# A change to a kernel

A Trainium2 kernel in raw Bass. Each change is traced through the code before it is run; then its result is given, and at the end why.

## The inputs

From the reference program:

~~~python
D_MODEL = 1024
BATCH = 1
SEQ = 1024
DEPTH = 1
DEC_BATCH = 8
DEC_SEQ = 16
PAST_LEN = 256
CHUNK = 64
QBLOCK = 128
HEAD_DIM = 64
N_HEADS = D_MODEL // HEAD_DIM
GROUP_HEADS = N_HEADS // 4
SB_HEADS = GROUP_HEADS
SWA_HEADS = GROUP_HEADS
SWA_KV_HEADS = max(1, SWA_HEADS // 2)
SWA_GROUP = SWA_HEADS // SWA_KV_HEADS
WINDOW = 128
DIFF_HEADS = GROUP_HEADS
DIFF_QK_DIM = HEAD_DIM // 2
FOX_HEADS = GROUP_HEADS
D_FF = 4 * D_MODEL
PLE_DIM = 256
NUM_BUCKETS = 32
MAX_DISTANCE = 128
T5_HEADS = SWA_HEADS + DIFF_HEADS
RMS_EPS = 1e-6
NEG_INF = -1e30
IN_WIDTHS = ((SB_HEADS * HEAD_DIM,) * 3
             + (SWA_HEADS * HEAD_DIM, SWA_KV_HEADS * HEAD_DIM, SWA_KV_HEADS * HEAD_DIM)
             + (DIFF_HEADS * HEAD_DIM,) * 3
             + (FOX_HEADS * HEAD_DIM,) * 3
             + (FOX_HEADS,))
D_IN = sum(IN_WIDTHS)
kernel_name = "hybrid_streaming_encoder_step"
_drawn_inputs = setup_inputs
def setup_inputs(seed: int = 0) -> dict:
    key = jax.random.key(seed)
    ks = jax.random.split(key, 26)
    nrm = lambda k, shape, sc: jax.random.normal(k, shape, jnp.float32) * sc
    wk = min(WINDOW, PAST_LEN)
    return {
        "x_prompt": nrm(ks[0], (BATCH, SEQ, D_MODEL), 1.0),
        "x_sample": nrm(ks[1], (DEC_BATCH, DEC_SEQ, D_MODEL), 1.0),
        "cache_a_kv": nrm(ks[2], (DEPTH, DEC_BATCH, PAST_LEN, 2, SB_HEADS, HEAD_DIM), 1.0),
        "cache_b_kv": nrm(ks[3], (DEPTH, DEC_BATCH, wk, 2, SWA_KV_HEADS, HEAD_DIM), 1.0),
        "cache_c_kv": nrm(ks[4], (DEPTH, DEC_BATCH, PAST_LEN, 2, DIFF_HEADS, HEAD_DIM), 1.0),
        "cache_d_kv": nrm(ks[5], (DEPTH, DEC_BATCH, PAST_LEN, 2, FOX_HEADS, HEAD_DIM), 1.0),
        "cache_d_logf": jax.nn.log_sigmoid(2.0 + nrm(ks[6], (DEPTH, DEC_BATCH, PAST_LEN, FOX_HEADS), 0.5)),
        "p_prompt": nrm(ks[7], (DEPTH, BATCH, SEQ, PLE_DIM), 1.0),
        "p_sample": nrm(ks[8], (DEPTH, DEC_BATCH, DEC_SEQ, PLE_DIM), 1.0),
        "g_attn": 1.0 + nrm(ks[9], (DEPTH, D_MODEL), 0.05),
        "w_in": nrm(ks[10], (DEPTH, D_MODEL, D_IN), D_MODEL ** -0.5),
        "b_f": 2.0 + nrm(ks[11], (DEPTH, FOX_HEADS), 0.1),
        "swa_sinks": nrm(ks[12], (DEPTH, SWA_HEADS), 0.5),
        "lam_q": nrm(ks[13], (DEPTH, 2, DIFF_QK_DIM), 0.1),
        "lam_k": nrm(ks[14], (DEPTH, 2, DIFF_QK_DIM), 0.1),
        "diff_gain": 1.0 + nrm(ks[15], (DEPTH, HEAD_DIM), 0.05),
        "rel_bias": nrm(ks[16], (NUM_BUCKETS, T5_HEADS), 0.1),
        "w_out": nrm(ks[17], (DEPTH, D_MODEL, D_MODEL), D_MODEL ** -0.5),
        "g_mlp": 1.0 + nrm(ks[18], (DEPTH, D_MODEL), 0.05),
        "w_up": nrm(ks[19], (DEPTH, D_MODEL, D_FF), D_MODEL ** -0.5),
        "w_down": nrm(ks[20], (DEPTH, D_FF, D_MODEL), D_FF ** -0.5),
        "w_ple_gate": nrm(ks[21], (DEPTH, D_MODEL, D_MODEL), D_MODEL ** -0.5),
        "w_ple_proj": nrm(ks[22], (DEPTH, PLE_DIM, D_MODEL), PLE_DIM ** -0.5),
        "g_final": 1.0 + nrm(ks[23], (D_MODEL,), 0.05),
    }
def setup_inputs(seed=0):
    import zlib
    import numpy as np
    out = dict(_drawn_inputs(seed))
    spreads = {}
    factors = {'cache_d_logf': 6.569, 'swa_sinks': 8.0, 'lam_q': 3.683, 'lam_k': 6.49, 'diff_gain': 3.221}
    for name, (base, spread) in spreads.items():
        noise = np.random.default_rng([zlib.crc32(name.encode()), seed]).standard_normal(out[name].shape)
        drawn = base * np.exp(spread * noise) if base else spread * noise
        out[name] = __import__('jax').numpy.asarray(drawn.astype(out[name].dtype))
    for name, factor in factors.items():
        out[name] = (out[name] * factor).astype(out[name].dtype)
    return out
~~~

## The kernel

This version passes the check below. Parts that the changes do not touch are left out, as marked.

~~~python
from contextlib import ExitStack
import concourse.bass as bass
from concourse import mybir
F32 = mybir.dt.float32
F32R = mybir.dt.float32r
ALU = mybir.AluOpType
ACT = mybir.ActivationFunctionType
AX = mybir.AxisListType
P = 128
D = 1024
SEQ = 1024
DEC_B, DEC_S, PAST = 8, 16, 256
TILES = (SEQ + DEC_B * DEC_S) // P
SAMPLE = TILES - 1
KD = D // P
# ... lines 16 to 34 left out
V_COL = {"A": 0, "B": 256, "C": 384, "D": 640}
GROUPS = "ABCD"
HALF = {"A": HD, "B": HD, "C": HD // 2, "D": HD}
SCALE = {g: HALF[g] ** -0.5 for g in GROUPS}
DF_COL = 2816
def encoder(nc, i, o):
    with ExitStack() as ctx:
# ... lines 42 to 46 left out
        k2 = {g: [nc.dram_tensor(f"k_turned_{g}_{n}", ((1 if g == "B" else 2) * P, TILES * P), F32).ap() for n in PARTS] for g in GROUPS}
        kc2 = {g: [nc.dram_tensor(f"k_cache_turned_{g}_{n}", ((1 if g == "B" else 2) * P, DEC_B * (P if g == "B" else PAST)), F32).ap()
                   for n in PARTS] for g in GROUPS}
        heads = nc.dram_tensor("head_rows", (TILES * P, D), F32).ap()
# ... lines 51 to 102 left out
        with ExitStack() as mem:
# ... lines 104 to 108 left out
            xr = sb("x_rows", [P, 2, D])
            xn = sb("x_normed", [P, 2, D])
            gB = sb("g_attn_rows", [P, D])
# ... lines 112 to 162 left out
            PIECES = {"A": (("k", 0, 256), ("q", 0, 0), ("k", 1, 384), ("q", 1, 128)),
                      "B": (("k", 0, 256), ("q", 0, 0), ("q", 1, 128))}
            PIECES["C"] = PIECES["D"] = PIECES["A"]
# ... lines 166 to 169 left out
            for m, (blk, g, kind, pair, col, n) in enumerate(QK):
                if kind == "k":
                    loads_here = {"A": 2, "B": 2, "C": 2, "D": 2}[g]
                    if n < loads_here:
                        CACHE_LOADS.append((g, loads_here * pair + n))
                        TURNS[m] += [("c", len(CACHE_LOADS) - 1, x) for x in range(1 if g == "B" else 2)]
                    own = (((7, 8),) if g == "B" else ((0, 1, 2, 3), (4, 5, 6, 7), (8,)))
# ... lines 177 to 189 left out
            with nc.Block() as block:
                @block.sync
                def _(sp):
# ... lines 193 to 204 left out
                    def cache_load(x):
                        g, y = CACHE_LOADS[x]
                        w = P if g == "B" else 2 * P
# ... lines 208 to 260 left out
                def _(pool):
# ... lines 262 to 265 left out
                    def k_rows_out(x):
                        _, u = TURN_LIST[x]
                        f = u[1]
                        if u[0] == "k" and x + 1 == k_turned(f):
# ... lines 270 to 272 left out
                            if g == "B":
# ... lines 274 to 393 left out
                def _(dve):
                    def scale(t):
                        dve.wait_ge(sq, t + 1)
                        nc.vector.tensor_scalar(ms[:, t:t + 1], ss[:, t:t + 1], 1.0 / D, EPS, ALU.mult, ALU.add).then_inc(ms_d, 1)
# ... lines 398 to 595 left out
        with ExitStack() as mem:
# ... lines 597 to 617 left out
            ob = sb("head_out", [P, 2, TILES, HD])
            osq = sb("out_squared", [P, TILES, HD])
            st_ = sb("stats", [P, 64])
            S = [mem.enter_context(nc.psum_tensor(f"scores{x}", [P, W], F32)) for x in range(2)]
            TB = [mem.enter_context(nc.psum_tensor(f"turns{x}", [P, 512], F32)) for x in range(3)]
            OP = mem.enter_context(nc.psum_tensor("outs", [P, 512], F32))
            a_set = sem("att_zeros_set")
            first_in = sem("att_first_columns_in")
            pe_passed, pool_passed = sem("pe_passed_a_wait"), sem("pool_passed_a_wait")
            NAMES = {
                "job_in0": "loads of the even head", "job_in1": "loads of the odd head",
                "small_in0": "biases, gates and scalars of the even head", "small_in1": "of the odd head",
                "ks_in0": "cached keys of the even head", "ks_in1": "cached keys of the odd head",
                "turned": "PE: a bank of transposes is full", "v_in0": "loads of the values of a pair of heads of A or C",
                "v_in1": "the same of B or D", "spread": "GpSimd: the sample's queries and new keys are spread",
                "read0": "bank 0 is evacuated", "read1": "bank 1", "read2": "bank 2",
                "s_full": "PE: a unit's scores are in PSUM",
                "a_abs": "A: |z|", "a_exp": "A: exp(-|z|)", "a_ln": "A: ln(1 + exp(-|z|))",
                "a_sp": "A: softplus(z)", "a_sum": "A: summed from the newest key back",
                "a_logw": "A: log weights, the scores have been read", "a_ready": "A: weights can be transposed",
                "b_max": "B: negated row maximum without the sink", "m_ready": "B, C, D: a unit's negated row maximum",
                "e_ready": "B, C, D: a unit's exponentials, its scores have been read",
                "b_sink": "B: the sink's exponential",
                "c_recip": "C: 1 / the second map's row sum", "c_lam": "C: the second map's factor",
                "f_gates": "D: the sample's gates, queries less keys", "f_ready": "D: with their mask", "f_scores": "D: scores with gates",
                "c_ready": "C: weights can be transposed",
                "bd_ready": "GpSimd: the sample's weights for new keys, spread", "ot_full": "PE: the sample's output, turned",
                "ot_read": "it is in SBUF", "o_full": "PE: a tile's output is in PSUM", "o_read": "it is in SBUF",
                "o_sum": "B: row sum with the sink", "o_recip": "B, C, D: 1 / row sum",
                "n_sq": "C: squared outputs", "n_sum": "C: their sums", "n_mean": "C: mean squares", "n_ln": "C: their logs",
                "n_rstd": "C: 1 / rms", "n_scaled": "C: outputs scaled by it", "n_done": "C: the head's output is normed",
                "bias_near": "B: the negated sink; C: the sample's bias", "bias_sum": "B, C: a head's near bias with its mask",
                "bias_hi": "B, C: its high part", "bias_ready": "B, C: a head's bias tiles",
                "stored0": "an even head's output is stored", "stored1": "an odd head's",
            }
            q = {name: sem("att_" + name) for name in NAMES}
            JOBS = [(g, h) for pair in ("AB", "CD") for h in range(4) for g in pair]
            NT = TILES * len(JOBS)
            def group(i):
                return JOBS[i // TILES][0]
            def odd(i):
                return i // TILES % 2
            def value_buf(i):
                return GROUPS.index(group(i)) % 2
            def is_sample(i):
                return i % TILES == SAMPLE
            def cached(g):
                return 1 if g == "B" else 2
            def gated(i):
                return group(i) == "D" and not is_sample(i)
            def keys(i):
                n = P * (i % TILES + 1)
                if is_sample(i):
                    return P * cached(group(i)) + DEC_S
                return min(n, 2 * P) if group(i) == "B" else n
            def blocks(i):
                return cached(group(i)) + 1 if is_sample(i) else keys(i) // P
            def first_block(i):
                return i % TILES - keys(i) // P + 1
            UNITS = [(i, m) for i in range(NT) for m in range(2 if group(i) == "C" else 1)]
# ... lines 678 to 689 stand in the diff
                return sum(group(x) in groups for x, _ in UNITS[:u])
            ORDER = []
            for i_ in range(NT):
                ORDER += [("tile", i_, b) for b in range(0, blocks(i_), 4)]
            WHERE = {c: n for n, c in enumerate(ORDER)}
            def loads(g):
                return 12 if g == "C" else 6
            def small_loads(g):
                return {"A": 0, "B": 10, "C": 10, "D": 2 + DEC_B}[g]
            def nth(job):
                return sum(g == JOBS[job][0] for g, _ in JOBS[:job])
            def pairs_loaded(job):
                return sum(h % 2 == 0 and GROUPS.index(g) % 2 == GROUPS.index(JOBS[job][0]) % 2 for g, h in JOBS[:job + 1])
            def value_buf_used(job):
                return max((x for x in range(job) if GROUPS.index(JOBS[x][0]) % 2 == GROUPS.index(JOBS[job][0]) % 2), default=-1)
            def of_bias(job):
                return sum(g in "BC" for g, _ in JOBS[:job])
            def cache_loads(g):
                return 4 if g == "C" else 2
            def after(eng, name, k):
                if k > 0:
                    eng.wait_ge(q[name], k)
            def wait_read(eng, n):
                after(eng, f"read{n % 3}", n // 3 + 1)
            def wait_tile_turned(eng, i):
                last = WHERE[("tile", i, 4 * ((blocks(i) - 1) // 4))] + 1 if i >= 0 else 0
                after(eng, "turned", last)
            def wait_weights(eng, i):
                g = group(i)
                if g in "AC":
                    name = "a_ready" if g == "A" else "c_ready"
                    after(eng, name, tiles_before(i, g) + 1)
                else:
                    after(eng, "e_ready", units_before(UNIT[(i, 0)], "BCD") + 1)
            def unit_at(name, i, m):
                return units_before(UNIT[(i, m)], "BCD") + 1
            def weight_buffers(i):
                x = 2 * (i % 2)
                return (x, x + 1) if group(i) in "AC" else (x + i // 2 % 2,)
            def wait_weights_free(eng, i):
                wait_tile_turned(eng, max((k for k in range(i) if set(weight_buffers(k)) & set(weight_buffers(i))), default=-1))
            def probs(i):
                return pr[weight_buffers(i)[0]]
            def job_loaded(eng, job):
                e = job % 2
                after(eng, f"job_in{e}", 16 * sum(loads(JOBS[x][0]) for x in range(e, job + 1, 2)))
            def small_loaded(eng, job):
                e = job % 2
                after(eng, f"small_in{e}", 16 * sum(small_loads(JOBS[x][0]) for x in range(e, job + 1, 2)))
            def banks(i, scalar):
                every = list(range(0, blocks(i), 4))
                by_scalar = every if group(i) != "A" else every[:-1]
                return by_scalar if scalar else [b for b in every if b not in by_scalar]
            def evacuate_tile(eng, copy, i):
                for b in banks(i, eng is nc.scalar):
                    n = WHERE[("tile", i, b)]
                    k = min(4, blocks(i) - b) * P
                    after(eng, "turned", n + 1)
                    after(eng, "o_full", max(i - 1, 0))
                    copy(pt[i % 2][:, b * P:b * P + k], TB[n % 3][:, 0:k]).then_inc(q[f"read{n % 3}"], 1)
            with nc.Block() as block:
                @block.sync
                def _(sp):
                    def body():
                        for job, (g, h) in enumerate(JOBS):
                            j, e = h // 2, h % 2
                            x = job % 2
                            kvh = j if g == "B" else h
# ... lines 758 to 760 left out
                            if g in "BC":
                                hb = h + (4 if g == "C" else 0)
# ... lines 763 to 767 left out
                                src = i["rel_bias"][15, bass.ds(hb, 1)] if g == "C" else i["swa_sinks"][bass.ds(h, 1)]
                                sp.dma_start(hs[:, x:x + 1], src.partition_broadcast(P)).then_inc(small, 16)
                            if g == "D":
# ... lines 771 to 791 left out
                            if e == 0:
                                v, nb = GROUPS.index(g) % 2, DEC_B * cached(g)
                                w = HD if g == "B" else P
                                cache = i[f"cache_{g.lower()}_kv"]
                                vcol = 128 if g == "B" else 256
# ... lines 797 to 808 left out
                def _(pool):
                    pool.wait_ge(a_set, 4)
                    pool.sem_inc(pool_passed, 1)
                    def spread_new(job):
                        s = job * TILES + SAMPLE
                        n = keys(s)
# ... lines 815 to 840 left out
                    def body():
                        spread_operands(0)
                        for job in range(len(JOBS)):
# ... lines 844 to 846 left out
                            if JOBS[job][0] == "C":
# ... lines 848 to 850 left out
                def _(act):
                    nc.scalar.preload_act_table_set("natural_log_exp_and_others")
                    def softplus(i):
                        k = tiles_before(i, "A") + 1
                        b, z = pr[weight_buffers(i)[1]][:, 0:keys(i)], score(i, 0)[:, 0:keys(i)]
                        after(act, "s_full", UNIT[(i, 0)] + 1)
                        if i >= 2 and group(i - 2) != "A":
# ... lines 858 to 863 left out
                    def stick_weights(i):
                        after(act, "a_logw", tiles_before(i, "A") + 1)
                        wait_weights_free(act, i)
                        nc.scalar.activation(probs(i)[:, 0:keys(i)], cs[i % 2][:, 0:keys(i)], ACT.Exp).then_inc(q["a_ready"], 1)
                    def exponentials(i):
                        g, x, n = group(i), i % 2, keys(i)
                        for m in range(2 if g == "C" else 1):
                            mx, sm = (24 + 2 * x + m, 28 + 2 * (i % 4) + m) if g == "C" else (x, 8 + i % 4)
                            src = probs(i) if gated(i) else score(i, m)
                            act.wait_ge(q["m_ready"], unit_at("m_ready", i, m))
                            if m == 0:
                                wait_weights_free(act, i)
                            nc.scalar.activation(pr[weight_buffers(i)[m]][:, 0:n], src[:, 0:n], ACT.Exp, bias=st_[:, mx:mx + 1],
                                                 accum_out=st_[:, sm:sm + 1]).then_inc(q["e_ready"], 1)
                            if g == "B":
                                nc.scalar.activation(st_[:, 12 + i % 4:13 + i % 4], hs[:, odd(i):odd(i) + 1], ACT.Exp,
                                                     bias=st_[:, mx:mx + 1]).then_inc(q["b_sink"], 1)
# ... lines 881 to 885 left out
                    def store(job):
                        (g, h), x = JOBS[job], job % 2
                        if g == "C":
# ... lines 889 to 893 left out
                    def body():
                        softplus(0)
                        for s in range(NT + 4):
                            if 1 <= s <= NT and group(s - 1) == "A":
                                stick_weights(s - 1)
                            g = group(s) if s < NT else None
                            if 2 <= s < NT + 2:
# ... lines 901 to 904 left out
                            if g == "C":
                                exponentials(s)
                            if g in ("B", "D"):
                                exponentials(s)
                            if s + 1 < NT and group(s + 1) == "A":
                                softplus(s + 1)
                            if s >= 7 and is_sample(s - 7) and group(s - 7) == "C":
                                norm(nth((s - 7) // TILES))
                            late = 9 if s >= 9 and group(s - 9) == "C" and is_sample(s - 9) else 4
                            if s >= late and is_sample(s - late) and (group(s - late) == "C") == (late == 9):
                                store((s - late) // TILES)
                    body()
                    for k in range(RAW):
                        split_hi(B_OUT, k)
                    for e in range(2):
                        after(act, f"stored{e}", 16 * len(JOBS[e::2]))
                @block.vector
                def _(dve):
                    nc.vector.tensor_copy(ident_r[:, :], ident).then_inc(a_set, 1)
                    nc.vector.tensor_copy(tri_r[:, :], msk[:, C_SA:C_SA + 2 * P]).then_inc(a_set, 1)
                    for part in range(2):
                        nc.vector.memset(qz[part][:, :, :].bitcast(F32), 0.0).then_inc(a_set, 1)
                    dve.wait_ge(a_set, 4)
                    def sample_gates(job):
                        e = job % 2
                        small_loaded(dve, job)
                        nc.vector.tensor_scalar(bs[:, e, :], bs[:, e, :], fq[:, e, SAMPLE:TILES], -1.0, ALU.subtract, ALU.mult).then_inc(q["f_gates"], 1)
                        after(dve, "f_gates", nth(job) + 1)
                        new = bs[:, e, PAST:PAST + DEC_S]
                        nc.vector.tensor_tensor(new, new, msk[:, C_TCA:C_TCA + DEC_S], ALU.add).then_inc(q["f_ready"], 1)
                    def bias(job):
                        g, e = JOBS[job][0], job % 2
                        k = of_bias(job) + 1
                        small_loaded(dve, job)
                        m = C_BM if g == "B" else C_CM
                        if g == "B":
                            nc.vector.tensor_scalar(nhs[:, e:e + 1], hs[:, e:e + 1], -1.0, None, ALU.mult).then_inc(q["bias_near"], 1)
                            nc.vector.tensor_tensor(bi[:, e, :], bi[:, e, :], msk[:, m:m + 2 * P], ALU.add).then_inc(q["bias_sum"], 1)
                        else:
                            nc.vector.tensor_scalar(bs[:, e, 0:P + DEC_S], bs[:, e, 0:P + DEC_S], hs[:, e:e + 1], None, ALU.subtract).then_inc(q["bias_near"], 1)
                            nc.vector.scalar_tensor_tensor(bi[:, e, :], bi[:, e, :], hs[:, e:e + 1], msk[:, m:m + 2 * P],
                                                           ALU.subtract, ALU.add).then_inc(q["bias_sum"], 1)
                        after(dve, "bias_near", k)
                        after(dve, "bias_sum", k)
                        nc.vector.tensor_copy(bih[:, e, :], bi[:, e, :]).then_inc(q["bias_hi"], 1)
                        after(dve, "bias_hi", k)
                        nc.vector.tensor_tensor(bil[:, e, :], bi[:, e, :], bih[:, e, :], ALU.subtract).then_inc(q["bias_ready"], 1)
                    def stick_breaking(i):
                        n, x, k = keys(i), i % 2, tiles_before(i, "A")
                        b, c, z = pr[weight_buffers(i)[1]][:, 0:n], cs[x][:, 0:n], score(i, 0)[:, 0:n]
                        after(dve, "a_ln", k + 1)
                        nc.vector.scalar_tensor_tensor(b, z, 0.0, b, ALU.max, ALU.add).then_inc(q["a_sp"], 1)
                        after(dve, "a_sp", k + 1)
                        after(dve, "a_ready", max(k - 1, 0))
                        nc.vector.tensor_tensor_scan(c[:, ::-1], b[:, ::-1], b[:, ::-1], 0.0, ALU.add, ALU.max).then_inc(q["a_sum"], 1)
                        after(dve, "a_sum", k + 1)
                        nc.vector.tensor_tensor(c, z, c, ALU.subtract).then_inc(q["a_logw"], 1)
                    def maximum(i):
                        g, x, n = group(i), i % 2, keys(i)
                        for m in range(2 if g == "C" else 1):
                            u = UNIT[(i, m)]
                            col = 24 + 2 * x + m if g == "C" else x
                            after(dve, "s_full", u + 1)
                            src = score(i, m)
                            if gated(i):
                                wait_weights_free(dve, i)
                                src = probs(i)
                                nc.vector.scalar_tensor_tensor(src[:, 0:n], score(i, m)[:, 0:n], fq[:, odd(i), i % TILES:i % TILES + 1], cs[odd(i)][:, 0:n],
                                                               ALU.add, ALU.subtract).then_inc(q["f_scores"], 1)
                                after(dve, "f_scores", sum(gated(y) for y in range(i + 1)))
                            if g != "B":
                                nc.vector.tensor_reduce(st_[:, col:col + 1], src[:, 0:n], AX.X, ALU.max, negate=True).then_inc(q["m_ready"], 1)
                            else:
                                nc.vector.tensor_reduce(st_[:, 40 + i % 4:41 + i % 4], src[:, 0:n], AX.X, ALU.max, negate=True).then_inc(q["b_max"], 1)
                    def maximum_with_sink(i):
                        after(dve, "b_max", tiles_before(i, "B") + 1)
                        after(dve, "b_sink", tiles_before(i, "B") - 1)
                        nc.vector.tensor_tensor(st_[:, i % 2:i % 2 + 1], st_[:, 40 + i % 4:41 + i % 4], nhs[:, odd(i):odd(i) + 1], ALU.min).then_inc(q["m_ready"], 1)
                    def sum1_reciprocal(i):
                        x, sum1 = i % 2, 29 + 2 * (i % 4)
                        dve.wait_ge(q["e_ready"], unit_at("e_ready", i, 1))
                        nc.vector.reciprocal(st_[:, 16 + x:17 + x], st_[:, sum1:sum1 + 1]).then_inc(q["c_recip"], 1)
                    def map_factor(i):
                        x, sum0 = i % 2, 28 + 2 * (i % 4)
                        after(dve, "c_recip", tiles_before(i, "C") + 1)
                        nc.vector.scalar_tensor_tensor(st_[:, 18 + x:19 + x], st_[:, sum0:sum0 + 1], lam[:, 1:2], st_[:, 16 + x:17 + x],
                                                       ALU.mult, ALU.mult).then_inc(q["c_lam"], 1)
                    def combine(i):
                        x, n = i % 2, keys(i)
                        p0, p1 = pr[2 * x][:, 0:n], pr[2 * x + 1][:, 0:n]
                        after(dve, "c_lam", tiles_before(i, "C") + 1)
                        nc.vector.scalar_tensor_tensor(p0, p1, st_[:, 18 + x:19 + x], p0, ALU.mult, ALU.add).then_inc(q["c_ready"], 1)
                    def sum_with_sink(i):
                        after(dve, "b_sink", tiles_before(i, "B") + 1)
                        nc.vector.tensor_tensor(st_[:, 44 + i % 4:45 + i % 4], st_[:, 8 + i % 4:9 + i % 4], st_[:, 12 + i % 4:13 + i % 4], ALU.add).then_inc(q["o_sum"], 1)
                    def sum_reciprocal(i):
                        if group(i) == "B":
                            col = 44 + i % 4
                            after(dve, "o_sum", tiles_before(i, "B") + 1)
                        else:
                            col = 28 + 2 * (i % 4) if group(i) == "C" else 8 + i % 4
                            dve.wait_ge(q["e_ready"], unit_at("e_ready", i, 0))
                        nc.vector.reciprocal(st_[:, 48 + i % 4:49 + i % 4], st_[:, col:col + 1]).then_inc(q["o_recip"], 1)
                    def out(i):
                        g, e, t, x = group(i), odd(i), i % TILES, i % 2
                        dst, src = ob[:, e, t, :], OP[:, HD * x:HD * (x + 1)]
                        after(dve, "o_full", i + 1)
                        if t == 0:
                            after(dve, f"stored{e}", 16 * (i // TILES // 2))
                        if g == "A":
                            nc.vector.tensor_copy(dst, src).then_inc(q["o_read"], 1)
                            return
                        after(dve, "o_recip", tiles_before(i, "BCD") + 1)
                        nc.vector.tensor_scalar(dst, src, st_[:, 48 + i % 4:49 + i % 4], None, ALU.mult).then_inc(q["o_read"], 1)
                    def norm(e):
                        ssq = st_[:, 52:52 + TILES]
                        after(dve, "n_sq", e + 1)
                        nc.vector.tensor_reduce(ssq, osq[:, :, :], AX.X, ALU.add).then_inc(q["n_sum"], 1)
                        after(dve, "n_sum", e + 1)
                        nc.vector.tensor_scalar(ssq, ssq, 1.0 / HD, EPS, ALU.mult, ALU.add).then_inc(q["n_mean"], 1)
                    def body():
                        for s in range(NT + 4):
                            of_c = 1 <= s <= NT and group(s - 1) == "C"
                            g_out = group(s - 3) if 3 <= s < NT + 3 else None
                            a_out = g_out == "A" and not is_sample(s - 3)
                            if 2 <= s < NT + 2 and group(s - 2) == "A":
                                evacuate_tile(nc.vector, nc.vector.tensor_copy, s - 2)
                            if a_out:
                                out(s - 3)
                            if s < NT:
                                (stick_breaking if group(s) == "A" else maximum)(s)
                            if s < NT and group(s) == "B":
                                maximum_with_sink(s)
                            if g_out == "B":
                                sum_with_sink(s - 3)
                            if of_c:
                                sum1_reciprocal(s - 1)
                            if g_out in ("B", "C", "D"):
                                sum_reciprocal(s - 3)
# ... lines 1044 to 1047 left out
                            if 3 <= s < NT + 3 and not a_out:
                                out(s - 3)
                            nxt = s // TILES + 1
                            if s % TILES == 7 and nxt < len(JOBS) and JOBS[nxt][0] != "A":
                                (sample_gates if JOBS[nxt][0] == "D" else bias)(nxt)
                            if s >= 6 and is_sample(s - 6) and group(s - 6) == "C":
# ... lines 1054 to 1058 left out
                def _(pe):
# ... lines 1060 to 1062 left out
                    def added(i):
                        g, e, n = group(i), odd(i), keys(i)
                        if is_sample(i) and g == "D":
# ... lines 1066 to 1077 left out
                    def scores(i):
                        g, e, t, n, job = group(i), odd(i), i % TILES, keys(i), i // TILES
                        if i == 0:
                            pe.wait_ge(first_in, 16 * 6)
                        if (i == 4 if job == 0 else t == 0):
                            job_loaded(pe, job)
                        if t == 0:
                            if g in "BC":
                                after(pe, "bias_ready", of_bias(job) + 1)
                            if g == "D":
                                after(pe, "f_ready", nth(job) + 1)
                        if is_sample(i):
                            after(pe, "spread", 3 * (job + 1))
                            after(pe, f"ks_in{e}", 16 * sum(cache_loads(JOBS[x][0]) for x in range(e, job + 1, 2)))
                        maps = range(2 if g == "C" else 1)
                        n_own = {m: (slice(HD * m, HD * m + HD) if g == "C" else slice(0, P)) for m in maps}
                        befores = [score_before(UNIT[(i, m)]) for m in maps]
                        for x in befores:
                            if x < 0:
                                after(pe, "e_ready", 0)
                            elif group(UNITS[x][0]) == "A":
                                after(pe, "a_logw", tiles_before(UNITS[x][0], "A") + 1)
                            elif x == max(befores):
                                pe.wait_ge(q["e_ready"], unit_at("e_ready", *UNITS[x]))
                        if is_sample(i):
                            for b in range(DEC_B):
                                for part in range(2):
                                    for m in maps:
                                        own = n_own[m]
                                        nc.tensor.matmul(score(i, m)[:, 0:n], qz[part][own, e, P * b:P * (b + 1)], ks[own, e, b, 0:n],
                                                         start=(b, part) == (0, 0), stop=False, skip_group_check=True)
                        else:
                            k0 = P * first_block(i)
                            for c in range(0, n, 512):
                                w = min(512, n - c)
                                for part in range(2):
                                    for m in maps:
                                        own = n_own[m]
                                        nc.tensor.matmul(score(i, m)[:, c:c + w], qt[part][own, e, P * t:P * (t + 1)],
                                                         kt[own, e, k0 + c:k0 + c + w], start=part == 0, stop=False, skip_group_check=True)
                        for m in maps:
                            for c, unit_, mat in added(i):
                                last = nc.tensor.matmul(score(i, m)[:, c:c + mat.shape[-1]], unit_, mat, start=False, stop=True, skip_group_check=True)
                            last.then_inc(q["s_full"], 1)
                    def turn_back(i):
                        after(pe, "ot_read", i // TILES + 1)
                        after(pe, "o_read", i)
                        nc.tensor.transpose(OP[:, HD * (i % 2):HD * (i % 2 + 1)], ot[:, :], ident[0:HD, 0:HD]).then_inc(q["o_full"], 1)
                    def turn_tile(i):
                        wait_weights(pe, i)
                        src = probs(i)
                        for b in range(0, blocks(i), 4):
                            n = WHERE[("tile", i, b)]
                            wait_read(pe, n - 3)
                            for y in range(b, min(b + 4, blocks(i))):
                                block_src = src[:, y * P:(y + 1) * P]
                                if is_sample(i) and y == cached(group(i)):
                                    after(pe, "bd_ready", i // TILES + 1)
                                    block_src = bd[:, :]
                                last = nc.tensor.transpose(TB[n % 3][:, (y - b) * P:(y - b + 1) * P], block_src, ident)
                            last.then_inc(q["turned"], 1)
                    def values(i):
                        e, nb, c = value_buf(i), blocks(i), cached(group(i))
                        own = slice(0, HD) if group(i) == "B" else slice(HD * (JOBS[i // TILES][1] % 2), HD * (JOBS[i // TILES][1] % 2) + HD)
                        w = pt[i % 2]
                        dst = OP[:, HD * (i % 2):HD * (i % 2 + 1)]
                        for b in range(0, nb, 4):
                            wait_read(pe, WHERE[("tile", i, b)])
                        after(pe, "o_read", i)
                        if i % TILES == 0 and JOBS[i // TILES][1] % 2 == 0:
                            after(pe, f"v_in{e}", 32 * pairs_loaded(i // TILES))
                        if not is_sample(i):
                            for y in range(nb):
                                last = nc.tensor.matmul(dst, w[:, y * P:(y + 1) * P], vr[:, e, first_block(i) + y, own], start=y == 0, stop=y == nb - 1)
                            last.then_inc(q["o_full"], 1)
                            return
                        o_t = OP[0:HD, P:2 * P]
                        nc.tensor.matmul(o_t, vr[:, e, SAMPLE, own], w[:, c * P:(c + 1) * P], start=True, stop=False, skip_group_check=True)
                        for b in range(DEC_B):
                            for y in range(c):
                                last = nc.tensor.matmul(o_t[:, DEC_S * b:DEC_S * (b + 1)], vc[:, e, b * c + y, own],
                                                        w[:, y * P + DEC_S * b:y * P + DEC_S * (b + 1)], start=False,
                                                        stop=(b, y) == (DEC_B - 1, c - 1), skip_group_check=True)
                        last.then_inc(q["ot_full"], 1)
                    def keep_moving(i):
                        g, t = group(i), i % TILES
                        wide = 4 <= t < SAMPLE
                        n = WHERE[("tile", i, 0)]
                        wait_read(pe, n - 3)
                        for _ in range({"A": 3 if t >= 3 else 1, "B": 2, "C": 7 if wide else 3, "D": 0}[g]):
                            nc.tensor.matmul(TB[n % 3][:, :], ident_r[:, :], kt[:, odd(i), 0:512], start=True, stop=True, skip_group_check=True)
# ... lines 1169 to 1178 stand in the diff
                                values(s - 2)
                            if 3 <= s < NT:
                                keep_moving(s)
                        turn_back(NT - 1)
                    body()
        both.close()
        XT = ctx.enter_context(ExitStack())
        WH[1] = XT.enter_context(nc.sbuf_tensor("w_hi_odd_b", [P, SLOTS, 512], F32R))
        WL[1] = XT.enter_context(nc.sbuf_tensor("w_lo_odd_b", [P, SLOTS, 512], F32R))
        XH = XT.enter_context(nc.sbuf_tensor("xt2_hi", [P, TILES, KD, P], F32R))
        XL = XT.enter_context(nc.sbuf_tensor("xt2_lo", [P, TILES, KD, P], F32R))
        H = XT.enter_context(nc.sbuf_tensor("h_rows", [P, TILES, D], F32))
        h_add = sem("h_added")
        with ExitStack() as mem:
            def sb(name, shape, dt=F32):
                return mem.enter_context(nc.sbuf_tensor(name, shape, dt))
            hr = sb("head_rows_in", [P, 2, D])
            xr = sb("residual_rows", [P, 2, 512])
            hn = sb("h_normed", [P, 2, D])
            gB = sb("g_mlp_rows", [P, D])
            sts = sb("h_stats", [P, 4, TILES])
            TP = [mem.enter_context(nc.psum_tensor(f"otp{x}", [P, 512], F32)) for x in range(2)]
            M = [mem.enter_context(nc.psum_tensor(f"omm{x}", [P, 512], F32)) for x in range(3)]
            g_in = sem("g_mlp_in")
            hr_in = [sem(f"head_rows_in{x}_sem") for x in range(2)]
            xr_in = [sem(f"residual_in{x}") for x in range(2)]
            mm_full = sem("outproj_mm_full")
            sq, mean, root, rstd, normed = (sem("h_" + n) for n in ("squared", "mean", "root", "rstd", "normed_done"))
            with nc.Block() as block:
                @block.sync
                def _(sp):
                    for k in range(SLOTS):
                        w_load(sp, (B_OUT + 1) * SLOTS + k, k % RAW, half_block(i["w_out"], 1, k))
                    for k in range(SLOTS):
                        w_load(sp, B_MLP * SLOTS + k, k % RAW, up_slot(0, k))
                @block.gpsimd
                def _(pool):
                    def load_x(n):
                        half, t = n // TILES, n % TILES
                        if n >= 2:
                            pool.wait_ge(h_add, n - 1)
                        nc.gpsimd.dma_start(xr[:, n % 2, :], rows(i["x_prompt"], i["x_sample"], t)[:, 512 * half:512 * half + 512]).then_inc(xr_in[n % 2], 16)
                    for t in range(TILES):
                        if t >= 2:
                            pool.wait_ge(turn_full, 2 * (N_OUT + t - 1))
                        nc.gpsimd.dma_start(hr[:, t % 2, :], heads[t * P:(t + 1) * P, :]).then_inc(hr_in[t % 2], 16)
                        load_x(t)
                        if t == 1:
                            nc.gpsimd.dma_start(gB[:, :], i["g_mlp"].partition_broadcast(P)).then_inc(g_in, 16)
                    for n in range(TILES, 2 * TILES):
                        load_x(n)
                @block.scalar
                def _(act):
                    for k in range(RAW, SLOTS):
                        split_hi(B_OUT, k)
                    turned_hi(N_OUT, 0, TP, XH)
                    for t in range(TILES):
                        if t + 1 < TILES:
                            turned_hi(N_OUT + t + 1, t + 1, TP, XH)
                        if t < SLOTS:
# ... lines 1239 to 1250 left out
                def _(dve):
# ... lines 1252 to 1266 left out
                    for t in range(TILES):
# ... lines 1268 to 1271 left out
                        nc.vector.tensor_scalar(sts[:, 1, t:t + 1], sts[:, 0, t:t + 1], 1.0 / D, EPS, ALU.mult, ALU.add).then_inc(mean, 1)
# ... lines 1273 to 1311 left out
        with ExitStack() as mem:
# ... lines 1313 to 1320 left out
            DN = [mem.enter_context(nc.psum_tensor(f"down{x}", [P, D], F32)) for x in range(2)]
# ... lines 1322 to 1330 left out
            with nc.Block() as block:
# ... lines 1332 to 1341 left out
                def _(pool):
# ... lines 1343 to 1346 left out
                    own = slice(V_COL["B"], V_COL["B"] + P)
# ... lines 1348 to 1474 left out
        with ExitStack() as mem:
# ... lines 1476 to 1482 left out
            gF = sb("g_final_rows", [P, D])
            sg = sb("gate", [P, 512])
            sts = sb("y_stats", [P, 4, TILES])
            TP = mem.enter_context(nc.psum_tensor("ftp", [P, D], F32))
# ... lines 1487 to 1495 left out
            with nc.Block() as block:
# ... lines 1497 to 1543 left out
                def _(dve):
# ... lines 1545 to 1547 left out
                    def final(t):
                        dve.wait_ge(sq, t + 1)
                        nc.vector.tensor_scalar(sts[:, 1, t:t + 1], sts[:, 0, t:t + 1], 1.0 / D, EPS, ALU.mult, ALU.add).then_inc(mean, 1)
# ... lines 1551 to 1606 left out
_SHAPES = {
    "x_prompt": (SEQ, D), "x_sample": (P, D),
    "cache_a_kv": (DEC_B * PAST, 512), "cache_b_kv": (DEC_B * 128, 256), "cache_c_kv": (DEC_B * PAST, 512),
    "cache_d_kv": (DEC_B * PAST, 512), "cache_d_logf": (DEC_B * PAST, 4),
    "p_prompt": (SEQ, PLE), "p_sample": (P, PLE), "g_attn": (D,), "w_in": (D, D_IN), "b_f": (4,),
    "swa_sinks": (4,), "lam_q": (64,), "lam_k": (64,), "diff_gain": (HD,), "rel_bias": (32, 8),
    "w_out": (D, D), "g_mlp": (D,), "w_up": (D, D_FF), "w_down": (D_FF, D), "w_ple_gate": (D, D),
    "w_ple_proj": (PLE, D), "g_final": (D,),
}
_OUTS = [
    ("y_prompt", (SEQ, D), (1, SEQ, D)), ("y_sample", (P, D), (DEC_B, DEC_S, D)),
# ... lines 1618 to 1659 left out
~~~

## The check

Each version is built for the chip and then run in the instruction-level simulator with its race detector on. The run must end, and the outputs must be finite and agree with the reference within bounds. A version can fail by a data race, a semaphore race, a deadlock, NaN or inf, wrong values, a read of memory that it has not written, or a refusal by the build. The simulator fills memory that was never written with NaN and refuses most reads of bytes that still belong to an earlier tile. The race detector takes semaphore waits and drains, with what follows from them, as order. Queue order serves between TensorE's matmuls and transposes, except in the row-tile case below; on another engine it does not order a compute instruction's write after an earlier compute instruction's read, whatever the distance. It also counts as data races, when nothing orders them, two engines on one PSUM bank and 32-partition quadrant, reads included; two matmuls from different row tiles of one tiling mode into one bank and quadrant; and two Pool instructions in which different Q7 cores both read or both write the same 16 partitions, the cores being counted from each operand's start partition. A wait on an engine's compute instruction covers its earlier compute instructions. Most reads of SBUF or PSUM bytes last written under another tensor's name are refused, padding included.

## Change 1, to the kernel above

~~~diff
--- before.py
+++ after.py
@@ -678,12 +678,15 @@
             UNIT = {u: n for n, u in enumerate(UNITS)}
             def halves(u):
                 i, _ = UNITS[u]
-                return (0, 1) if keys(i) > 512 or group(i) != "C" else (u // 2 % 2,)
+                return (0, 1) if keys(i) > 512 else (u // 2 % 2,)
             def score(i, m):
                 u = UNIT[(i, m)]
                 return S[u % 2][:, 512 * halves(u)[0]:]
             def score_before(u):
                 return max((x for x in range(u % 2, u, 2) if set(halves(x)) & set(halves(u))), default=-1)
+            def scores_two_ahead(i):
+                return keys(i) <= 512 and all(x < 0 or UNITS[x][0] <= i - 3
+                                              for x in (score_before(UNIT[(i, m)]) for m in range(2 if group(i) == "C" else 1)))
             def tiles_before(i, groups):
                 return sum(group(x) in groups for x in range(i))
             def units_before(u, groups):
@@ -1169,10 +1172,12 @@
                     def body():
                         scores(0)
                         for s in range(NT + 2):
-                            if s + 1 < NT:
+                            if s + 1 < NT and (s == 0 or not scores_two_ahead(s + 1)):
                                 scores(s + 1)
                             if 1 <= s <= NT:
                                 turn_tile(s - 1)
+                            if s + 2 < NT and scores_two_ahead(s + 2):
+                                scores(s + 2)
                             if s >= 3 and is_sample(s - 3):
                                 turn_back(s - 3)
                             if s >= 2:
~~~

### Trace

1. Hunk 1 changes `halves(u)`: any unit with at most 512 keys now takes one 512-column half of `S[u % 2]`, where only C did so before. `score` and `score_before` follow it. The new `scores_two_ahead(i)` needs at most 512 keys and previous bank users in tiles <= i-3. Hunk 2 changes PE's `body()`: such tiles have `scores(s + 2)` issued after `turn_tile(s - 1)`; other tiles keep `scores(s + 1)`.

2. Is each tile scored once and in order? Tile 1 comes at s=0 through `s == 0`. Tile 2 (u=2, no predecessor) also comes at s=0, and tile 3 at s=1. Tile 4 has 640 keys and comes at s=3. An ahead tile i is issued in step i-2, after i-1. `s_full` therefore still counts units in order, and tile NT-1 is covered by one branch or the other.

3. Do the banks hold? Halves start at column 0 or 512, and 512 fp32 fill one 2 KiB bank. Tiles 0, 2 and 4 of A use half 0, half 1 and both. Tile 4 waits for tile 2's `a_logw`, which covers tile 0 on DVE. B at i=10 (u=10, half 1) skips u=8 (half 0) and waits for u=6, `a_logw` 7. Reuse is ordered.

4. Can the early waits deadlock? `scores(72)` is issued at PE step 70: units 72 and 73 follow 68 and 69, and tile 69 = i-3. It needs `bias_ready`, which DVE makes at step 70. The printed DVE work there needs scores(70), issued at PE step 68, and values(67), at PE step 69. No cycle appears. The SP and Pool wait lines are left out, so their reload limits cannot be checked.

5. `s_full(i)` formerly implied that tile i-2's scores had been read. Who relied on that? In A, `softplus(i)` overwrites `pr[weight_buffers(i)[1]]`, read by the scan of i-2. ACT step i-1 runs `stick_weights(i - 2)` first, and its `after(act, "a_logw", ...)` covers that scan. The `cs` buffer has `after(dve, "a_ready", max(k - 1, 0))`. Both close.

6. B's maximum goes to the four-deep columns 40+i%4. The two-deep column i%2 is written in `maximum_with_sink` after `after(dve, "b_sink", tiles_before(i, "B") - 1)`, which reaches tile i-2. That increment follows the exponential that read the column, so B closes.

7. D writes the same two-deep column directly: `col = ... else x`, then `tensor_reduce(st_[:, col:col + 1], ...)`. ACT reads it as `bias=st_[:, mx:mx + 1]`, with mx = i%2. Does a wait on tile i-2's exponential remain?
 D0 begins at i=81, u=90. Tile 83 has u=92, half 0, and 384 keys. Its last bank user is u=88, tile 80 (the C sample, 272 keys, half 0). Since 80 <= 83-3, it is issued at PE step 81 after `turn_tile(80)`. It waits for tile 80's `e_ready`, not tile 81's. Before the change both halves counted, so u=90, tile 81, had to be finished.

8. DVE's `maximum(83)` writes column 1, and `exponentials(81)` reads column 1. Other DVE waits: `wait_weights_free(dve, 83)` concerns buffer 3. Tile 81 uses buffer 2, and the last user is C tile 79, so it asks only for tile 79's transposes. `f_scores` is DVE's own. At step 82, `sum_reciprocal(79)` waits for tile 79's exponential.

9. Can the output path supply the order? `out(79)` at DVE step 82 waits for `values(79)`, hence for the evacuation of tile 79. In ACT's body the slot for s-2 work stands before `exponentials(s)`, so that evacuation precedes `exponentials(81)` and does not cover it. PE has not reached `turn_tile(81)` when it issues scores(83). Lines 1044 to 1047 are left out; the printed helpers still unplaced, `map_factor` and `combine`, concern C, and tile 81 is D. Nothing printed supplies the missing order.

10. Tile 84 (u=93, half 0) follows u=89, tile 80, and is also issued ahead; its maximum writes column 0 while `exponentials(82)` may be reading it. The pattern repeats in D. The Trainium skill's architecture overview states that engines run in parallel and synchronise only by semaphores, so DVE's write and ACT's read stay unordered.

11. Banks, issue order and the A and B scratch come out sound, and no deadlock shows. The unordered overwrite of D's negated maximum in `st_` is met first, at tile 83, whatever the actual timing. A data race report is forecast.

Verdict before the run: it fails with a data race (chance of passing: 7 in 100).

### Result

The version failed with a data race.

~~~text
RaceCondition: Single-core race (core 0)
WRITE(stats) without proper synchronization with prior op READ(stats) which is Activation instruction #664, but this WRITE is only synchronized with Activation instructions through #663.
Prior Instruction I-4758 : ACT Activation wait:S[att_turned]>=100 out=[dt.float32@probs2_set:[[1024, 128], [1, 128]], dt.float32@stats_set+9:[[64, 128], [1, 1]]] in=[dt.float32@probs2_set:[[1024, 128], [1, 128]], dt.float32@stats_set+1:[[64, 128], [1, 1]], 1, 0] func=ActivationFunctionType.Exp  update:S[att_e_ready]++1
Current Instruction I-6393 : DVE TensorReduce wait:S[att_f_scores]>=3 out=[dt.float32@stats_set+1:[[64, 128], [1, 1]]] in=[dt.float32@probs3_set:[[1024, 128], [1, 384]]] op=AluOpType.max axis=AxisListType.X negate=True  update:S[att_m_ready]++1
~~~

## Trying a fix

Step 7 of the trace, with step 8, found this. The current TensorReduce writes `stats_set+1` from `probs3_set` over 384 keys: tile 83. Prior Activation #664, I-4758, reads that column as the bias of tile 81's 128-key exponential in `probs2_set`; DVE's order reaches only #663.

~~~diff
--- before.py
+++ after.py
@@ -976,4 +976,6 @@
                                                                ALU.add, ALU.subtract).then_inc(q["f_scores"], 1)
                                 after(dve, "f_scores", sum(gated(y) for y in range(i + 1)))
+                            if g == "D":
+                                dve.wait_ge(q["e_ready"], unit_at("e_ready", i - 2, 0))
                             if g != "B":
                                 nc.vector.tensor_reduce(st_[:, col:col + 1], src[:, 0:n], AX.X, ALU.max, negate=True).then_inc(q["m_ready"], 1)
~~~

The wait puts every D maximum, the sample's included, after the exponential of tile i-2 that read its column. That exponential needs only earlier DVE work and PE work issued before the current tile is reached, so no cycle appears. C is scored ahead only at tile 72, whose columns are unused, and B keeps its sink wait. The remaining risk is a reload or spread in the left-out SP and Pool lines that relied on the old scoring order. Chance of passing: 80 in 100.

The patched version passed the check.

The pass confirms the wait as a cure, with the early scores kept; it was not run on a chip. The forecast's "the exponential of tile i-2 that read its column" fails for the first two tiles of a D job: there tile i-2 is C and uses columns from 24. The feared conflict in left-out SP and Pool lines did not show. What is given up is the overlap of tile 83's reduction with tile 81's exponential, and the same overlap at the third tile of each later D job.

## Why change 1 failed

The deciding rule comes from the check's detector and the Trainium skill's architecture overview: engines synchronise only through semaphores, and unsynchronised access to the same memory is a real hazard. Before the change, from the third tile of a D job on, PE's scores waited for `e_ready` of the tile two back, and DVE inherited that through `s_full`. A chip is exposed; how far values would move was not run.

The trace in hindsight. The forecast was right. Steps 7 to 9 decided it.

Step 10 is false: "`exponentials(82)` may be reading it". Before `maximum(84)`, DVE step 83 runs `out(80)`, which waits for `o_full` 81. That is `turn_back(80)`, issued at PE step 83 after `turn_tile(82)`, whose `wait_weights` covers tile 82's exponential. Tile 84 is ordered. In this D job only tile 83, the third, is exposed; the third tile of each later D job recounts the same way. The new wait therefore adds order that was missing at those tiles alone.

Step 9 placed ACT's evacuation in left-out lines; the limit in the race report fits that guess. The failing run did not settle the deadlock question of step 4 for the full program, but the patched version, with the same early scores, ran to the end and passed.

To carry over. When a change relaxes a wait for the reuse of a buffer so that an engine can run ahead, list every other buffer, down to a statistics column, whose reuse was ordered only through that wait, and trace each of its writers and readers, the tiles at group boundaries included.
